# A change to a kernel

A Trainium2 kernel in Tile for eight cores. Each change is traced through the code before it is run; then its result is given, and at the end why.

## The reference

~~~python
import jax, jax.numpy as jnp
from jax import lax
import numpy as np
D_MODEL = 1024
BATCH = 1
SEQ = 256
DEPTH = 2
N_A_LAYERS = DEPTH // 2
N_B_LAYERS = DEPTH - N_A_LAYERS
D_FF = 2816
D_RNN = 1344
N_LRU_BLOCKS = 16
LRU_BLOCK = D_RNN // N_LRU_BLOCKS
CONV_WIDTH = 4
LRU_C = 8.0
N_HEADS = 16
HEAD_DIM = 64
D_ATTN = N_HEADS * HEAD_DIM
Q_BLOCK = 128
EPS = 1e-6
kernel_name = "yoco_rglru_forgetting_attention_macaron"
def rms_norm(x, g):
    xf = x.astype(jnp.float32)
    y = xf * lax.rsqrt(jnp.mean(xf * xf, axis=-1, keepdims=True) + EPS)
    return (y * g.astype(jnp.float32)).astype(x.dtype)
def swiglu(x, w_gate, w_up, w_down):
    return (jax.nn.silu(x @ w_gate) * (x @ w_up)) @ w_down
def causal_depthwise_conv(x, w, b):
    S = x.shape[1]
    xp = jnp.pad(x, ((0, 0), (CONV_WIDTH - 1, 0), (0, 0)))
    y = b
    for k in range(CONV_WIDTH):
        y = y + xp[:, k:k + S] * w[k]
    return y
def rg_lru(x, w_a, b_a, w_x, b_x, lam):
    Bn, S, _ = x.shape
    xb = x.reshape(Bn, S, N_LRU_BLOCKS, LRU_BLOCK)
    r = jax.nn.sigmoid(jnp.einsum('bsnc,ncd->bsnd', xb, w_a).reshape(Bn, S, D_RNN) + b_a)
    i = jax.nn.sigmoid(jnp.einsum('bsnc,ncd->bsnd', xb, w_x).reshape(Bn, S, D_RNN) + b_x)
    log_a = -LRU_C * r.astype(jnp.float32) * jax.nn.softplus(-lam.astype(jnp.float32))
    a = jnp.exp(log_a)
    u = jnp.sqrt(-jnp.expm1(2.0 * log_a)) * (i * x).astype(jnp.float32)
    def combine(c1, c2):
        a1, b1 = c1
        a2, b2 = c2
        return a1 * a2, a2 * b1 + b2
    _, h = lax.associative_scan(combine, (a, u), axis=1)
    return h.astype(x.dtype)
def recurrent_block(x, w_in, conv_w, conv_b, w_a, b_a, w_x, b_x, lam, w_out):
    gx = x @ w_in
    gate, rec = gx[..., :D_RNN], gx[..., D_RNN:]
    rec = causal_depthwise_conv(rec, conv_w, conv_b)
    rec = rg_lru(rec, w_a, b_a, w_x, b_x, lam)
    return (jax.nn.gelu(gate) * rec) @ w_out
def shared_kv(h, g, w_kv, w_f, b_f):
    Bn, S, _ = h.shape
    hn = rms_norm(h, g)
    kv = (hn @ w_kv).reshape(Bn, S, 2, N_HEADS, HEAD_DIM)
    k = kv[:, :, 0].transpose(0, 2, 1, 3)
    v = kv[:, :, 1].transpose(0, 2, 1, 3)
    log_f = jax.nn.log_sigmoid((hn @ w_f + b_f).astype(jnp.float32))
    c = jnp.cumsum(log_f, axis=1).transpose(0, 2, 1)
    return k, v, c
def forgetting_attention(xq, w_q, w_o, k, v, c):
    Bn, S, _ = xq.shape
    q = (xq @ w_q).reshape(Bn, S, N_HEADS, HEAD_DIM).transpose(0, 2, 1, 3) * (HEAD_DIM ** -0.5)
    outs = []
    for blk in range(S // Q_BLOCK):
        q0 = blk * Q_BLOCK
        end = q0 + Q_BLOCK
        logits = jnp.einsum('bhqd,bhkd->bhqk', q[:, :, q0:end], k[:, :, :end]).astype(jnp.float32)
        logits = logits + c[:, :, q0:end, None] - c[:, :, None, :end]
        qpos = q0 + jnp.arange(Q_BLOCK)
        kpos = jnp.arange(end)
        logits = jnp.where(kpos[None, :] <= qpos[:, None], logits, -jnp.inf)
        p = jax.nn.softmax(logits, axis=-1).astype(v.dtype)
        outs.append(jnp.einsum('bhqk,bhkd->bhqd', p, v[:, :, :end]))
    o = jnp.concatenate(outs, axis=2).transpose(0, 2, 1, 3).reshape(Bn, S, D_ATTN)
    return o @ w_o
def setup_float32(seed: int = 0) -> dict:
    key = jax.random.key(0)
    ks = iter(jax.random.split(key, 40))
    f32 = jnp.float32
    def nrm(shape, fan_in):
        return jax.random.normal(next(ks), shape, f32) * (fan_in ** -0.5)
    def gain(shape):
        return 1.0 + 0.05 * jax.random.normal(next(ks), shape, f32)
    def small(shape):
        return 0.02 * jax.random.normal(next(ks), shape, f32)
    L, NA, NB = DEPTH, N_A_LAYERS, N_B_LAYERS
    x = jax.random.normal(next(ks), (BATCH, SEQ, D_MODEL), f32)
    u = jax.random.uniform(next(ks), (NA, D_RNN), f32, minval=0.9, maxval=0.999)
    a0 = u ** (1.0 / LRU_C)
    rg_lambda = jnp.log(a0) - jnp.log1p(-a0)
    return {
        "x": x,
        "ffn1_pre_g": gain((L, D_MODEL)),
        "ffn1_w_gate": nrm((L, D_MODEL, D_FF), D_MODEL),
        "ffn1_w_up": nrm((L, D_MODEL, D_FF), D_MODEL),
        "ffn1_w_down": nrm((L, D_FF, D_MODEL), D_FF),
        "ffn1_post_g": gain((L, D_MODEL)),
        "mix_pre_g": gain((L, D_MODEL)),
        "mix_post_g": gain((L, D_MODEL)),
        "ffn2_pre_g": gain((L, D_MODEL)),
        "ffn2_w_gate": nrm((L, D_MODEL, D_FF), D_MODEL),
        "ffn2_w_up": nrm((L, D_MODEL, D_FF), D_MODEL),
        "ffn2_w_down": nrm((L, D_FF, D_MODEL), D_FF),
        "ffn2_post_g": gain((L, D_MODEL)),
        "rg_w_in": nrm((NA, D_MODEL, 2 * D_RNN), D_MODEL),
        "rg_conv_w": nrm((NA, CONV_WIDTH, D_RNN), CONV_WIDTH),
        "rg_conv_b": small((NA, D_RNN)),
        "rg_w_a": nrm((NA, N_LRU_BLOCKS, LRU_BLOCK, LRU_BLOCK), LRU_BLOCK),
        "rg_b_a": small((NA, D_RNN)),
        "rg_w_x": nrm((NA, N_LRU_BLOCKS, LRU_BLOCK, LRU_BLOCK), LRU_BLOCK),
        "rg_b_x": small((NA, D_RNN)),
        "rg_lambda": rg_lambda,
        "rg_w_out": nrm((NA, D_RNN, D_MODEL), D_RNN),
        "kv_norm_g": gain((D_MODEL,)),
        "w_kv": nrm((D_MODEL, 2 * D_ATTN), D_MODEL),
        "w_fgate": nrm((D_MODEL, N_HEADS), D_MODEL),
        "b_fgate": jax.random.uniform(next(ks), (N_HEADS,), f32, minval=1.0, maxval=4.0),
        "attn_w_q": nrm((NB, D_MODEL, D_ATTN), D_MODEL),
        "attn_w_o": nrm((NB, D_ATTN, D_MODEL), D_ATTN),
    }
def reference_float32(x, ffn1_pre_g, ffn1_w_gate, ffn1_w_up, ffn1_w_down, ffn1_post_g,
              mix_pre_g, mix_post_g,
              ffn2_pre_g, ffn2_w_gate, ffn2_w_up, ffn2_w_down, ffn2_post_g,
              rg_w_in, rg_conv_w, rg_conv_b, rg_w_a, rg_b_a, rg_w_x, rg_b_x, rg_lambda, rg_w_out,
              kv_norm_g, w_kv, w_fgate, b_fgate, attn_w_q, attn_w_o):
    h = x
    k = v = c = None
    for layer in range(DEPTH):
        if layer == N_A_LAYERS:
            k, v, c = shared_kv(h, kv_norm_g, w_kv, w_fgate, b_fgate)
        f = swiglu(rms_norm(h, ffn1_pre_g[layer]), ffn1_w_gate[layer], ffn1_w_up[layer], ffn1_w_down[layer])
        h = h + 0.5 * rms_norm(f, ffn1_post_g[layer])
        hn = rms_norm(h, mix_pre_g[layer])
        if layer < N_A_LAYERS:
            j = layer
            m = recurrent_block(hn, rg_w_in[j], rg_conv_w[j], rg_conv_b[j], rg_w_a[j], rg_b_a[j],
                                rg_w_x[j], rg_b_x[j], rg_lambda[j], rg_w_out[j])
        else:
            j = layer - N_A_LAYERS
            m = forgetting_attention(hn, attn_w_q[j], attn_w_o[j], k, v, c)
        h = h + rms_norm(m, mix_post_g[layer])
        f = swiglu(rms_norm(h, ffn2_pre_g[layer]), ffn2_w_gate[layer], ffn2_w_up[layer], ffn2_w_down[layer])
        h = h + 0.5 * rms_norm(f, ffn2_post_g[layer])
    return h
_drawn_inputs = setup_float32
def setup_float32(seed=0):
    import zlib
    import numpy as np
    out = dict(_drawn_inputs(seed))
    spreads = {}
    factors = {'rg_b_a': 8.0, 'rg_b_x': 8.0}
    for name, (base, spread) in spreads.items():
        noise = np.random.default_rng([zlib.crc32(name.encode()), seed]).standard_normal(out[name].shape)
        drawn = base * np.exp(spread * noise) if base else spread * noise
        out[name] = __import__('jax').numpy.asarray(drawn.astype(out[name].dtype))
    for name, factor in factors.items():
        out[name] = (out[name] * factor).astype(out[name].dtype)
    return out
def setup_inputs():
    return {k: jnp.asarray(v).astype(jnp.bfloat16) for k, v in setup_float32(0).items()}
def reference(**inputs):
    out = reference_float32(**{k: v.astype(jnp.float32) for k, v in inputs.items()})
    return jax.tree.map(lambda v: v.astype(jnp.bfloat16), out)
~~~

## The kernel

This version passes the check below. Parts that the changes do not touch are left out, as marked.

~~~python
import ml_dtypes
import numpy as np
from concourse import mybir
import concourse.bass as bass
from concourse.masks import make_identity
BF = mybir.dt.bfloat16
F32 = mybir.dt.float32
I32 = mybir.dt.int32
ALU = mybir.AluOpType
AF = mybir.ActivationFunctionType
AX = mybir.AxisListType
NCORE = 8
SEQ = 256
D = 1024
KD = D // 128
FF = 2816 // NCORE
FT = [0, 128, 224]
RN = 1344
RC = RN // NCORE
LB = 84
NCH = 4
T = SEQ // NCH
TO = T // NCORE
EPS = 1e-6
RM = 1597163007.0
RK = 0.41845249106775806
RS = -3.192782686806177
RC0 = 4.582501825809571
ALLG = [list(range(8))]
SYNC = mybir.DependencyInfo(mybir.DependencyClass.Sync, mybir.DependencyReason.DATA)
def input_shard_spec():
    A = ("core_a", "core_b", "hbm")
# ... lines 33 to 52 left out
def kernel(tc, ins, outs):
    nc = tc.nc
    out = outs[0]
    with (
        tc.sbuf_pool(name="w", bufs=1) as wp,
        tc.sbuf_pool(name="s", bufs=2) as sp,
        tc.sbuf_pool(name="r", bufs=1) as rp,
        tc.psum_pool(name="pm", bufs=5) as pm,
        tc.psum_pool(name="psm", bufs=3) as psm,
    ):
        K = Kernel(tc, ins, out, wp, sp, rp, pm, psm)
        K.build()
class Kernel:
    def __init__(self, tc, ins, out, wp, sp, rp, pm, psm):
        self.tc, self.nc, self.ins, self.out = tc, tc.nc, ins, out
        self.wp, self.sp, self.rp, self.pm, self.psm = wp, sp, rp, pm, psm
    def mm(self):
        return self.pm.tile([128, 512], F32, name="mm")
    def small(self, n):
        return self.psm.tile([128, 512], F32, name="sm")
    def dma(self, out, in_):
        inst = self.nc.sync.dma_start(out=out, in_=in_)
        if self.gate is not None:
            self.tc.add_manual_dep(inst.ins, self.gate.ins.name, SYNC, reason="pace the loads")
        return inst
    def ffn_tiles(self, name, l):
        wp = self.wp
        n = "f2b" if (name, l) == ("ffn2", 1) else name
        W = [wp.tile([128, KD, FF], BF, name=f"{n}g"), wp.tile([128, KD, FF], BF, name=f"{n}u"),
             wp.tile([128, 3, D], BF, name=f"{n}d")]
        self.nc.gpsimd.memset(W[2][0:32, 2], 0.0)
        return W
    def ffn_pieces(self, name, l, W, n=2):
# ... lines 86 to 90 left out
        ps = []
# ... lines 92 to 96 left out
        return ps
    def pump(self, n, gate):
        self.gate = gate
        for _ in range(n):
            if self.pieces:
                self.pieces.pop(0)()
        self.gate = None
    def build(self):
        nc, tc, ins, wp, sp = self.nc, self.tc, self.ins, self.wp, self.sp
        self.gate = None
        nc.scalar.add_instruction(mybir.InstLoadActFuncSet(act_func_set_id=6, name=nc.get_next_instruction_name()))
        self.ident = wp.tile([128, 128], BF, name="ident")
        make_identity(nc, self.ident[:])
        xs = wp.tile([128, 2, D], BF, name="xs")
        xv = ins["x"][0].rearrange("(a p) d -> p a d", p=128)
        gB = wp.tile([128, D], BF, name="gB")
# ... lines 113 to 115 left out
        crow = wp.tile([8, RC], BF, name="crow")
# ... lines 117 to 126 left out
        NG = 16
        grow = wp.tile([NG, D], BF, name="grow")
        nc.gpsimd.memset(grow[:], 0.0)
        bf2 = wp.tile([33, 1], BF, name="bf2")
        nc.gpsimd.memset(bf2[:], 0.0)
        self.onesD = wp.tile([128, 128], BF, name="onesD")
        nc.vector.memset(self.onesD[:], 1.0 / D)
        hi = float(np.float32(EPS / KD).astype(ml_dtypes.bfloat16))
        self.ones2 = wp.tile([2, 128], BF, name="ones2")
        nc.vector.memset(self.ones2[:], 1.0)
        self.epsr = wp.tile([2, 3 * KD * TO], BF, name="epsr")
# ... lines 138 to 147 left out
        xo = wp.tile([NCH * TO, D], BF, name="xo")
# ... lines 149 to 151 left out
        win = wp.tile([128, KD, 384], BF, name="win")
        nc.gpsimd.memset(win[:, :, 2 * RC:], 0.0)
        wv_ = ins["rg_w_in"][0].rearrange("(k p) (h f) -> p k h f", p=128, h=2)
        wa = wp.tile([97, 2, 128], BF, name="wa")
        wx = wp.tile([97, 2, 128], BF, name="wx")
        dg = wp.tile([97, 4, 2, 128], BF, name="dg")
# ... lines 158 to 160 left out
        wout = wp.tile([LB, 2, D], BF, name="wout")
        def rgsmall():
            for t_, nm, bn in ((wa, "rg_w_a", "rg_b_a"), (wx, "rg_w_x", "rg_b_x")):
                self.dma(t_[0:LB, :, 0:LB], ins[nm][0].rearrange("n c d -> c n d"))
                self.dma(t_[96:97, :, 0:LB], ins[bn][:, :].rearrange("o (n c) -> o n c", n=2))
            self.dma(dg[96:97, 0, :, 0:LB], ins["rg_conv_b"][:, :].rearrange("o (n c) -> o n c", n=2))
        rgp = [lambda h=h: self.dma(win[:, :, h * RC:h * RC + RC], wv_[:, :, h, bass.ds(pid * RC, RC)]) for h in (1, 0)]
        rgp += [rgsmall, lambda: self.dma(wout[:], ins["rg_w_out"][0].rearrange("(n c) d -> c n d", n=2))]
        wkv = wp.tile([128, KD, 2, 128], BF, name="wkv")
        kvv = ins["w_kv"][:, :].rearrange("(k p) (h f) -> p k h f", p=128, h=2)
        wf2 = wp.tile([128, KD, 2], BF, name="wf2")
        wf = wp.tile([128, KD, 33], BF, name="wf")
        nc.gpsimd.memset(wf[:], 0.0)
        wq = wp.tile([128, KD, 128], BF, name="wq")
        wo = wp.tile([128, D], BF, name="wo")
        def fgate():
            self.dma(wf2[:], ins["w_fgate"][:, :].rearrange("(k p) f -> p k f", p=128))
            self.dma(bf2[0:1, :], ins["b_fgate"][0:1].unsqueeze(0))
            self.dma(bf2[32:33, :], ins["b_fgate"][1:2].unsqueeze(0))
            nc.gpsimd.tensor_copy(out=wf[:, :, 0:1], in_=wf2[:, :, 0:1])
            nc.gpsimd.tensor_copy(out=wf[:, :, 32:33], in_=wf2[:, :, 1:2])
            nc.gpsimd.tensor_copy(out=self.bfc[:], in_=bf2[:])
        self.mask = wp.tile([128, 128], BF, name="mask")
# ... lines 184 to 194 left out
        NS = len(stages)
# ... lines 196 to 198 left out
        for s in range(NS):
            for c in range(NCH):
                self.rx[s, c] = wp.tile([128, NCORE, KD, TO], BF, name=f"rx{s}_{c}")
                shared.append(self.rx[s, c][:])
                if s < NS - 1:
                    self.ev[s, c] = wp.tile([128, NCORE, KD, TO], BF, name=f"ev{s}_{c}")
                    shared.append(self.ev[s, c][:])
        self.evr = {}
        for s in range(NS - 1):
            if stages[s + 1] == "ffn":
                for c in range(NCH):
                    self.evr[s, c] = wp.tile([128, NCORE, TO], F32, name=f"evr{s}_{c}")
                    shared.append(self.evr[s, c][:])
        for c in range(NCH):
            self.ev["kv", c] = wp.tile([128, NCORE, KD, TO], BF, name=f"evkv_{c}")
            shared.append(self.ev["kv", c][:])
        self.og = [wp.tile([T, D], BF, name=f"og{c}") for c in range(NCH)]
# ... lines 216 to 219 left out
        self.gpre = [("mix_pre_g", 0), ("ffn2_pre_g", 0), ("ffn1_pre_g", 1), ("mix_pre_g", 1), ("ffn2_pre_g", 1), None]
        E = mybir.EngineType
        with tc.collective(replica_groups=ALLG, shared_outs=shared, sems=len(shared)) as cc:
            self.cc = cc
            self.semi = 0
            N = NS * NCH
            def body(i):
                s, c = divmod(i, NCH)
                if s == 0:
                    rhs = lambda k: self.xnT[:, k, c * T:(c + 1) * T]
                else:
                    rhs = lambda k: self.ev[s - 1, c][:, :, k, :]
                return getattr(self, stages[s])(s, c, Ws[s] if stages[s] == "ffn" else None, rhs)
# ... lines 233 to 243 left out
    def startup(self, xs, gB, crow):
        nc, wp, sp = self.nc, self.wp, self.sp
        self.xnT = wp.tile([128, KD, SEQ], BF, name="xnT")
        ss = wp.tile([128, 2], F32, name="ss0")
        rs = wp.tile([128, 2], F32, name="rs0")
        xg = wp.tile([128, 2, D], BF, name="xg")
        for i in range(2):
            junk = self.rp.tile([128, D], BF, name="junk")
            nc.scalar.activation(junk[:], xs[:, i], AF.Square, scale=1.0 / 32.0, accum_out=ss[:, i:i + 1])
        cT = self.cT = wp.tile([LB, 2, 8], F32, name="cT")
        ps = self.psm.tile([128, 2, 8], BF, name="sm")
# ... lines 255 to 258 left out
        warm = self.warm = wp.tile([1, 2], F32, name="warm")
        nc.vector.memset(warm[:], 0.0)
        nc.scalar.activation(warm[:], warm[:], AF.Tanh)
        for i in range(2):
            nc.vector.tensor_scalar(out=ss[:, i:i + 1], in0=ss[:, i:i + 1], scalar1=EPS, scalar2=None, op0=ALU.add)
            ops = self.rsqrt_ops(rs[:, i:i + 1], ss[:, i:i + 1], [128, 1], f"x{i}")
            ops[0]()
            nc.vector.tensor_tensor(out=xg[:, i], in0=xs[:, i], in1=gB[:], op=ALU.mult)
            for op in ops[1:]:
                op()
            dgl = wp.tile([128, 128], BF, name=f"dgl{i}")
            nc.vector.tensor_scalar(out=dgl[:], in0=self.ident[:], scalar1=rs[:, i:i + 1], scalar2=RK, op0=ALU.mult, op1=ALU.mult)
            for hf in range(2):
                ps = self.pm.tile([128, 4, 128], F32, name="mm")
                for k in range(4):
                    kk = hf * 4 + k
                    nc.tensor.matmul(ps[:, k, :], lhsT=xg[:, i, kk * 128:(kk + 1) * 128], rhs=dgl[:], start=True, stop=True)
                dst = self.xnT[:, hf * 4:hf * 4 + 4, i * 128:(i + 1) * 128]
                if hf == 0:
                    nc.scalar.copy(out=dst, in_=ps[:])
                else:
                    nc.vector.tensor_copy(out=dst, in_=ps[:])
        self.rec = wp.tile([97, 2, SEQ + 3], BF, name="rec")
        self.xc = wp.tile([97, 2, SEQ], BF, name="xc")
        self.hs = wp.tile([LB, 2, SEQ], F32, name="hs")
        self.kaug = wp.tile([97, 2, SEQ], BF, name="kaug")
        self.qaug = wp.tile([97, 2, SEQ], BF, name="qaug")
        self.ones33 = wp.tile([33, SEQ], F32, name="ones33")
        self.v = wp.tile([T, NCH, 128], BF, name="v")
        self.z = wp.tile([33, SEQ], F32, name="z")
        self.bfc = wp.tile([33, 1], F32, name="bfc")
        for t_ in (self.rec, self.xc, self.kaug, self.qaug):
            nc.gpsimd.memset(t_[:], 0.0)
        for o in (self.rec[96:97], self.xc[96:97], self.qaug[64:65], self.qaug[96:97], self.ones33[:]):
            nc.gpsimd.memset(o, 1.0)
    def startup2(self, grow, xo):
        nc, wp, sp = self.nc, self.wp, self.sp
        NO = NCH * TO
        self.h = [wp.tile([128, KD, TO], F32, name=f"h{c}") for c in range(NCH)]
        ps = self.psm.tile([128, KD, NO], BF, name="sm")
        for k in range(KD):
            nc.tensor.transpose(ps[:, k, :], xo[:, k * 128:(k + 1) * 128], self.ident[:NO, :NO])
        for c in range(NCH):
            nc.vector.tensor_copy(out=self.h[c][:], in_=ps[:, :, c * TO:(c + 1) * TO])
        gT = wp.tile([128, KD, 16], F32, name="gT")
        ps = self.psm.tile([128, KD, 16], BF, name="sm")
        for k in range(KD):
            nc.tensor.transpose(ps[:, k, :], grow[:, k * 128:(k + 1) * 128], self.ident[:16, :16])
        nc.vector.tensor_scalar(out=gT[:], in0=ps[:], scalar1=RK, scalar2=None, op0=ALU.mult)
        for nm in ("ffn1_post_g", "ffn2_post_g"):
            i = self.gidx[nm]
# ... lines 310 to 315 left out
    def lam(self, crow):
# ... lines 317 to 319 left out
        sp_ = wp.tile([LB, 2], F32, name="spl")
        e_ = wp.tile([LB, 2], F32, name="spe")
# ... lines 322 to 324 left out
        nc.vector.tensor_scalar(out=sp_[:], in0=lam, scalar1=-1.0, scalar2=0.0, op0=ALU.mult, op1=ALU.max)
        nc.vector.tensor_tensor(out=sp_[:], in0=sp_[:], in1=e_[:], op=ALU.add)
        self.m4 = wp.tile([LB, 3, 2], F32, name="m4")
        for i, f in enumerate((-4.0, -8.0, 4.0)):
            nc.vector.tensor_scalar(out=self.m4[:, i], in0=sp_[:], scalar1=f, scalar2=None, op0=ALU.mult)
    def next_sem(self):
        self.semi += 1
        return self.cc.sems[self.semi - 1]
    def a2a(self, dst, src):
        sem = self.next_sem()
        inc = self.cc.remote_dma_broadcast_einops(dst[:].rearrange("p r d t -> p r (d t)"), src[:].rearrange("p s d t -> p s (d t)"),
                                                  remote_sem=sem, rearrange="R p S f -> S p R f")
        self.cc.wait_inc(sem, inc, acquire=[dst[:]])
    def gather(self, dst, src):
        sem = self.next_sem()
        inc = self.cc.remote_dma_broadcast_einops(dst[:].rearrange("p r d t -> p r (d t)"), src[:].rearrange("p d t -> p (d t)"),
                                                  remote_sem=sem, repeat="R p f -> S p R f")
        self.cc.wait_inc(sem, inc, acquire=[dst[:]])
    def step(self, new, old, first, second):
        nc, sp = self.nc, self.sp
        run = lambda g, ph: g[ph]() if g is not None and ph in g else None
        kind = self.kind(new)
        isrg = self.isrg = self.kind(old) == "rg"
        run(old, "old_pre")
        if kind == "rg":
            run(new, "A1")
            run(new, "A1b")
            run(new, "A2")
        elif kind == "ffn":
            run(new, "pre")
        if second is not None and second["gpre"] is None:
            self.finish(second["c"], second["hb"])
            second = None
        if first is not None:
            self.post_sum(first)
        if kind == "ffn":
            run(new, "A1")
        run(old, "tr")
        ops = []
        live = [p for p in (second, first) if p is not None]
        if first is not None:
            ops.append(lambda: nc.vector.tensor_tensor(out=first["fg"][:], in0=first["psf"][:], in1=self.gcol(first["gpost"]), op=ALU.mult))
        if second is not None:
            ops += self.post_gain(second)
        side = run(old, "early") or []
        if kind == "rg":
            run_ops = side
            for k, op in enumerate(run_ops):
                op()
                if k in (0, 2, 3) and len(ops) > (1 if first is not None else 0):
                    ops.pop()()
            side = []
            run(old, "mid")
            ops[:0] = run(new, "la")
        if live:
            nst = len(live)
            ps = self.psm.tile([128, nst, KD, TO], F32, name="sm")
            r = sp.tile([128, nst, TO], F32, name=f"rstd{nst}")
            ms = sp.tile([128, nst, TO], F32, name=f"ms{nst}")
            nc.tensor.matmul(ps[:], lhsT=self.ones2[:], rhs=self.epsr[:, :nst * KD * TO], start=True, stop=False, skip_group_check=True)
            for q, p in enumerate(live):
                nc.tensor.matmul(ps[:, q], lhsT=self.onesD[:], rhs=p["sq"][:], start=False, stop=True, skip_group_check=True)
                p["r1"] = r[:, q]
                p["r"] = r[:, q].unsqueeze(1).to_broadcast([128, KD, TO])
            ops.append(lambda: nc.vector.tensor_reduce(out=ms[:], in_=ps[:].rearrange("p q d t -> p q t d"), axis=AX.X, op=ALU.add))
            ops += self.rsqrt_ops(r[:], ms[:], [128, nst, TO], f"rq{nst}")
        run(old, "mid0")
        if kind == "att":
            run(new, "pre")
        if kind != "rg" and not isrg:
            run(old, "mid")
        for op in side[:2]:
            op()
        side = side[2:]
        nfill = len(ops) - 4
        more = (run(new, "chain") or []) + (run(old, "fill") or [])
        for k, op in enumerate(ops):
            op()
            if side:
                side.pop(0)()
            elif more and k >= nfill:
                more.pop(0)()
        for op in side + more:
            op()
        run(old, "filled")
        if second is not None:
            self.post_send(second)
        run(new, "sc")
        if first is not None:
            self.post_h(first)
        if kind != "rg":
            run(new, "A2")
        if kind != "rg" and isrg:
            run(old, "mid")
        if first is not None and first["gpre"] is not None:
            first["sq"] = sp.tile([128, KD, TO], BF, name="sq2")
            nc.scalar.activation(first["sq"][:], self.h[first["c"]][:], AF.Square)
        run(new, "A2d")
    def kind(self, g):
        return None if g is None else g["kind"]
    def rsqrt(self, y, x, shape, tag="rq"):
        for op in self.rsqrt_ops(y, x, shape, tag):
            op()
    def rsqrt_ops(self, y, x, shape, tag):
        nc, sp = self.nc, self.sp
        y0 = sp.tile(shape, F32, name=f"{tag}y")[:]
        e = sp.tile(shape, F32, name=f"{tag}e")[:]
        v = nc.vector
        return [
            lambda: v.tensor_scalar(out=y0.bitcast(I32), in0=x.bitcast(I32), scalar1=-0.5, scalar2=RM, op0=ALU.mult, op1=ALU.add),
            lambda: v.tensor_tensor(out=e, in0=y0, in1=y0, op=ALU.mult),
            lambda: v.tensor_tensor(out=e, in0=e, in1=x, op=ALU.mult),
            lambda: v.scalar_tensor_tensor(out=e, in0=e, scalar=RS, in1=e, op0=ALU.add, op1=ALU.mult),
            lambda: v.scalar_tensor_tensor(out=y, in0=e, scalar=RC0, in1=y0, op0=ALU.add, op1=ALU.mult),
        ]
    def gcol(self, g):
        return self.gT[:, :, self.gidx[g[0]] + g[1]].unsqueeze(2).to_broadcast([128, KD, TO])
    def new_post(self, s, c):
        return dict(s=s, c=c, gpost=self.gpost[s], gpre=self.gpre[s])
    def post_sum(self, p):
        nc, sp = self.nc, self.sp
        psf = p["psf"] = self.psm.tile([128, KD, TO], F32, name="sm")
        rx = self.rx[p["s"], p["c"]]
        for r in range(NCORE):
            nc.tensor.matmul(psf[:], lhsT=self.ident[:], rhs=rx[:, r], start=(r == 0), stop=(r == NCORE - 1))
        p["sq"] = sp.tile([128, KD, TO], BF, name="sq")
        nc.scalar.activation(p["sq"][:], psf[:], AF.Square)
        p["fg"] = sp.tile([128, KD, TO], F32, name="fg")
    def post_h(self, p):
        nc, sp = self.nc, self.sp
        h = self.h[p["c"]]
        fg = p["fg"]
        nc.vector.tensor_tensor(out=fg[:], in0=fg[:], in1=p["r"], op=ALU.mult)
        if p["gpre"] is None:
            p["hb"] = sp.tile([128, KD, TO], BF, name="hb")
            nc.vector.tensor_tensor(out=p["hb"][:], in0=h[:], in1=fg[:], op=ALU.add)
            return
        m = nc.vector.tensor_tensor(out=h[:], in0=h[:], in1=fg[:], op=ALU.add)
        if (p["s"], p["c"]) in self.evr:
            hn = sp.tile([128, KD, TO], BF, name="hn")
            m = nc.vector.tensor_tensor(out=hn[:], in0=h[:], in1=self.gcol(p["gpre"]), op=ALU.mult)
            self.gather(self.ev[p["s"], p["c"]], hn)
        if not self.isrg:
            self.pump(2, m)
    def post_gain(self, p):
        nc, sp = self.nc, self.sp
        h = self.h[p["c"]]
        ops = []
        if (p["s"], p["c"]) not in self.evr:
            p["hg"] = sp.tile([128, KD, TO], F32, name="hg")
            ops.append(lambda: nc.vector.tensor_tensor(out=p["hg"][:], in0=h[:], in1=self.gcol(p["gpre"]), op=ALU.mult))
        if p["s"] == 2:
            p["hk"] = sp.tile([128, KD, TO], F32, name="hk")
            gk = self.gT[:, :, 12].unsqueeze(2).to_broadcast([128, KD, TO])
            ops.append(lambda: nc.vector.tensor_tensor(out=p["hk"][:], in0=h[:], in1=gk, op=ALU.mult))
        return ops
    def post_send(self, p):
        nc, sp = self.nc, self.sp
        s, c = p["s"], p["c"]
        if (s, c) in self.evr:
            sem = self.next_sem()
            dst = self.evr[s, c]
            inc = self.cc.remote_dma_broadcast_einops(dst[:], p["r1"], remote_sem=sem, repeat="R p f -> S p R f")
            self.cc.wait_inc(sem, inc, acquire=[dst[:]])
        else:
            hn = sp.tile([128, KD, TO], BF, name="hn")
            nc.vector.tensor_tensor(out=hn[:], in0=p["hg"][:], in1=p["r"], op=ALU.mult)
            self.gather(self.ev[s, c], hn)
        if s == 2:
            hkn = sp.tile([128, KD, TO], BF, name="hkn")
            nc.vector.tensor_tensor(out=hkn[:], in0=p["hk"][:], in1=p["r"], op=ALU.mult)
            self.gather(self.ev["kv", c], hkn)
    def down(self, s, c, kt):
        nc, sp = self.nc, self.sp
        fs = sp.tile([128, NCORE, KD, TO], BF, name="fs")
        fv = fs[:].rearrange("p s d t -> p d s t")
        per = min(4, 512 // T)
        for b in range(KD // per):
            ps = self.pm.tile([128, per, T], F32, name="mm")
            for j in range(per):
                dt = b * per + j
                for i, (w, r) in enumerate(kt):
                    nc.tensor.matmul(ps[:, j], lhsT=w(dt), rhs=r, start=(i == 0), stop=(i == len(kt) - 1))
            m = nc.scalar.copy(out=fv[:, b * per:(b + 1) * per], in_=ps[:].rearrange("p d (s t) -> p d s t", s=NCORE))
        if s == 1:
            self.pump(2, m)
        self.a2a(self.rx[s, c], fs)
    def proj(self, tiles, rhs, halves=2):
        nc = self.nc
        n = KD // halves
        seen = set()
        for hf in range(halves):
            for bank, o, w in tiles:
                for k in range(hf * n, (hf + 1) * n):
                    st = bank not in seen
                    seen.add(bank)
                    m = nc.tensor.matmul(o, lhsT=w(k), rhs=rhs(k), start=st, stop=(k == KD - 1), skip_group_check=True)
        return m
    def ffn(self, s, c, W, rhs):
        nc, sp = self.nc, self.sp
        L = {}
        n = KD // 2
        def up(hf, which=(0, 1)):
            wg, wu, wd = W
            if "pg" not in L:
                L["pg"] = self.pm.tile([128, 3, T], F32, name="mm")
                L["pu"] = self.pm.tile([128, 3, T], F32, name="mm")
            for o, w in [((L["pg"], wg), (L["pu"], wu))[q] for q in which]:
                for j, f in enumerate(FT):
                    for k in range(hf * n, hf * n + n):
                        m = nc.tensor.matmul(o[:, j], lhsT=w[:, k, f:f + 128], rhs=rhs(k), start=(k == 0 and j == 0), stop=(k == KD - 1), skip_group_check=True)
            return m
        def a2():
            up(1)
            if s == 3:
                self.kv(c, L)
        def a2d():
            th = sp.tile([128, 3, T], BF, name="th")
            ac = L["ac"] = sp.tile([128, 3, T], BF, name="ac")
            cs = sp.tile([128, 3, T], BF, name="cs")
            if s == 0:
                nc.scalar.activation(th[:], L["pg"][:], AF.Tanh, scale=0.5)
                nc.vector.scalar_tensor_tensor(out=cs[:], in0=th[:], scalar=1.0, in1=L["pg"][:], op0=ALU.add, op1=ALU.mult)
                nc.vector.scalar_tensor_tensor(out=ac[:], in0=cs[:], scalar=0.5, in1=L["pu"][:], op0=ALU.mult, op1=ALU.mult)
            else:
                r2 = self.evr[s - 1, c][:].rearrange("p r t -> p (r t)").unsqueeze(1).to_broadcast([128, 3, T])
                gr = sp.tile([128, 3, T], F32, name="gr")
                nc.vector.tensor_tensor(out=gr[:], in0=L["pg"][:], in1=r2, op=ALU.mult)
                nc.scalar.activation(th[:], gr[:], AF.Tanh, scale=0.5)
                ur = sp.tile([128, 3, T], F32, name="ur")
                nc.vector.tensor_tensor(out=ur[:], in0=L["pu"][:], in1=r2, op=ALU.mult)
                nc.vector.scalar_tensor_tensor(out=cs[:], in0=gr[:], scalar=0.5, in1=ur[:], op0=ALU.mult, op1=ALU.mult)
                nc.vector.scalar_tensor_tensor(out=ac[:], in0=th[:], scalar=1.0, in1=cs[:], op0=ALU.add, op1=ALU.mult)
            if s == 3:
                if c == NCH - 1:
                    nc.scalar.add_instruction(mybir.InstLoadActFuncSet(act_func_set_id=6, name=nc.get_next_instruction_name()))
                    self.az = sp.tile([33, SEQ], F32, name="az")
                self.kv2(c, L)
                if c == NCH - 1:
                    self.zact(0)
        def dn():
            ac, wd = L["ac"], W[2]
            self.down(s, c, [((lambda dt, j=j: wd[:, j, dt * 128:(dt + 1) * 128]), ac[:, j]) for j in range(3)])
            if s == 3 and c < NCH - 1:
                self.kv3(c, L)
        if s == 3 and c == NCH - 1:
            return {"kind": "ffn", "pre": lambda: up(0, (0,)), "A1": lambda: up(0, (1,)), "A2": a2, "A2d": a2d, "mid0": lambda: self.zact(1),
                    "mid": dn, "fill": self.zsum, "filled": lambda: (self.zrows(), self.kv3(c, L))}
        return {"kind": "ffn", "pre": lambda: up(0, (0,)), "A1": lambda: up(0, (1,)), "A2": a2, "A2d": a2d, "mid": dn}
    def rg(self, s, c, W, rhs):
        nc, sp = self.nc, self.sp
        win = self.win
        c0 = c * T
        L = {}
        t = lambda nm, dt=F32: sp.tile([LB, 2, T], dt, name=nm)
        xc = self.xc
        def pre():
            pr = self.pm.tile([128, 2, T], F32, name="mm")
            self.proj([(0, pr[:, n], (lambda k, n=n: win[:, k, RC + n * LB:RC + n * LB + 128])) for n in range(2)], rhs, 1)
            nc.scalar.copy(out=self.rec[:LB, :, 3 + c0:3 + c0 + T], in_=pr[:LB])
        def a1b():
            pg = self.pm.tile([128, 2, T], F32, name="mm")
            self.proj([(0, pg[:, n], (lambda k, n=n: win[:, k, n * LB:n * LB + 128])) for n in range(2)], rhs, 1)
            pc = self.pm.tile([128, 2, T], F32, name="mm")
            for n in range(2):
                for k in range(4):
                    nc.tensor.matmul(pc[:, n], lhsT=self.dg[:, k, n, :], rhs=self.rec[:, n, c0 + k:c0 + k + T], start=(k == 0), stop=(k == 3))
            nc.scalar.copy(out=xc[:LB, :, c0:c0 + T], in_=pc[:LB])
            g = L["g"] = t("g", BF)
# ... lines 594 to 599 left out
        def a2():
            pz = self.pm.tile([128, 2, 2, T], F32, name="mm")
            for gi, w in enumerate((self.wa, self.wx)):
                for n in range(2):
                    nc.tensor.matmul(pz[:, gi, n], lhsT=w[:, n, :], rhs=xc[:, n, c0:c0 + T], start=True, stop=True)
            tz = L["tz"] = sp.tile([LB, 2, 2, T], F32, name="tz")
            nc.scalar.activation(tz[:], pz[:LB], AF.Tanh, scale=0.5)
        def mkla():
            la = t("la")
            spb = self.m4[:, 0].unsqueeze(2).to_broadcast([LB, 2, T])
            nc.vector.scalar_tensor_tensor(out=la[:], in0=L["tz"][:, 0], scalar=1.0, in1=spb, op0=ALU.add, op1=ALU.mult)
            tl, a2_, a = t("tl"), t("a2"), t("a")
            L.update(tl=tl, a2=a2_, a=a, la=la)
            nc.scalar.activation(tl[:], la[:], AF.Tanh, scale=-1.0)
            nc.scalar.activation(a2_[:], la[:], AF.Exp, scale=2.0)
            return []
        def chain():
            ix, w1 = L["ix"], L["w1"] = t("ix"), t("w1")
            return [lambda: nc.vector.scalar_tensor_tensor(out=ix[:], in0=L["tz"][:, 1], scalar=1.0, in1=xc[:LB, :, c0:c0 + T], op0=ALU.add, op1=ALU.mult),
                    lambda: nc.vector.scalar_tensor_tensor(out=w1[:], in0=L["a2"][:], scalar=1.0, in1=L["tl"][:], op0=ALU.add, op1=ALU.mult)]
        def a2d():
            nc.scalar.activation(L["a"][:], L["la"][:], AF.Exp)
            tg = L["tg"] = t("tg", BF)
            nc.scalar.activation(tg[:], L["g3"][:], AF.Tanh, scale=0.7978845608028654)
            nc.scalar.activation(tg[:], tg[:], AF.Identity, bias=1.0)
        def early():
            sq, u, y = t("sqw"), t("u"), t("y", BF)
            L["y"] = y
            ge, ix2 = L["ge"], L["ix2"]
            ops = self.rsqrt_ops(sq[:], L["w1"][:], [LB, 2, T], "rg")
            ops.append(lambda: nc.vector.scalar_tensor_tensor(out=u[:], in0=ix2[:], scalar=0.25 * RK, in1=sq[:], op0=ALU.mult, op1=ALU.mult))
            init = lambda n: 0.0 if c == 0 else self.hs[:, n, c0 - 1:c0]
            ops += [lambda n=n: nc.vector.tensor_tensor_scan(out=self.hs[:, n, c0:c0 + T], data0=L["a"][:, n], data1=u[:, n], initial=init(n), op0=ALU.mult, op1=ALU.add)
                    for n in range(2)]
            ops.append(lambda: nc.vector.tensor_tensor(out=y[:], in0=self.hs[:, :, c0:c0 + T], in1=ge[:], op=ALU.mult))
            return ops
        def pool():
            ge, ix2 = L["ge"], L["ix2"] = t("ge", BF), t("ix2")
            nc.gpsimd.tensor_tensor(out=ix2[:], in0=L["ix"][:], in1=L["w1"][:], op=ALU.mult)
            nc.gpsimd.tensor_tensor(out=ge[:], in0=L["tg"][:], in1=L["g"][:], op=ALU.mult)
        def dn():
            self.down(s, c, [((lambda dt, n=n: self.wout[:, n, dt * 128:(dt + 1) * 128]), L["y"][:, n]) for n in range(2)])
        return {"kind": "rg", "la": mkla, "chain": chain, "A1": pre, "A1b": a1b, "A2": a2, "A2d": a2d, "early": early, "old_pre": pool, "mid": dn}
    def kv(self, c, L):
        nc, sp = self.nc, self.sp
        c0 = c * T
        ev = self.ev["kv", c]
        pk = L["pk"] = self.pm.tile([128, 3, T], F32, name="mm")
        rhs = lambda k: ev[:, :, k, :]
        self.proj([(0, pk[:, 0], lambda k: self.wkv[:, k, 0, :]), (0, pk[:128, 2], lambda k: self.wkv[:, k, 1, :]), (0, pk[:33, 1], lambda k: self.wf[:, k, :])], rhs, halves=1)
    def kv2(self, c, L):
        nc, sp = self.nc, self.sp
        c0 = c * T
        pk = L["pk"]
        vT = L["vT"] = sp.tile([128, T], BF, name="vT")
        nc.vector.tensor_copy(out=vT[:], in_=pk[:, 2])
        for h in range(2):
            nc.scalar.copy(out=self.kaug[0:64, h, c0:c0 + T], in_=pk[64 * h:64 * h + 64, 0])
        nc.scalar.activation(self.z[:, c0:c0 + T], pk[:33, 1], AF.Identity, bias=self.bfc[:])
    def kv3(self, c, L):
        nc, sp = self.nc, self.sp
        pv = self.pm.tile([128, 128], BF, name="mm")
        nc.tensor.transpose(pv[:T], L["vT"][:], self.ident[:])
        nc.vector.tensor_copy(out=self.v[:, c], in_=pv[:T])
    def zact(self, part):
        nc, sp = self.nc, self.sp
        az = self.az
        if part == 0:
            nc.scalar.activation(az[:], self.z[:], AF.Abs)
        else:
            nc.scalar.activation(az[:], az[:], AF.Exp, scale=-1.0)
            nc.scalar.activation(az[:], az[:], AF.Ln, bias=1.0)
    def zsum(self):
        nc, sp = self.nc, self.sp
        nz = sp.tile([33, SEQ], F32, name="nz")
        cn = sp.tile([33, SEQ], F32, name="cn")
        hi = self.zhi = sp.tile([33, SEQ], BF, name="hi")
        lo = self.zlo = sp.tile([33, SEQ], BF, name="lo")
        v = nc.vector
        return [
            lambda: v.tensor_scalar(out=nz[:], in0=self.z[:], scalar1=-1.0, scalar2=0.0, op0=ALU.mult, op1=ALU.max),
            lambda: v.tensor_tensor(out=nz[:], in0=nz[:], in1=self.az[:], op=ALU.add),
            lambda: v.tensor_tensor_scan(out=cn[:], data0=self.ones33[:], data1=nz[:], initial=0.0, op0=ALU.mult, op1=ALU.add),
            lambda: v.tensor_copy(out=hi[:], in_=cn[:]),
            lambda: v.tensor_tensor(out=lo[:], in0=cn[:], in1=hi[:], op=ALU.subtract),
        ]
    def zrows(self):
        nc = self.nc
        for h in range(2):
            nc.scalar.copy(out=self.kaug[64:65, h, :], in_=self.zhi[32 * h:32 * h + 1])
            nc.vector.tensor_copy(out=self.kaug[96:97, h, :], in_=self.zlo[32 * h:32 * h + 1])
    def att(self, s, c, W, rhs):
        nc, sp = self.nc, self.sp
        c0 = c * T
        nk = c + 1
        n = nk * T
        L = {}
        def q():
            pq = self.pm.tile([128, T], F32, name="mm")
            self.proj([(0, pq[:], lambda k: self.wq[:, k, :])], rhs, halves=1)
            nc.scalar.mul(out=self.qaug[0:64, 0, c0:c0 + T], in_=pq[0:64], mul=0.125)
            nc.vector.tensor_scalar(out=self.qaug[0:64, 1, c0:c0 + T], in0=pq[64:128], scalar1=0.125, scalar2=None, op0=ALU.mult)
        def score():
            pS = L["pS"] = self.pm.tile([128, 2, n], F32, name="mm")
            for h in range(2):
                nc.tensor.matmul(pS[:T, h], lhsT=self.qaug[:, h, c0:c0 + T], rhs=self.kaug[:, h, 0:n], start=(h == 0), stop=False, skip_group_check=True)
                nc.tensor.matmul(pS[:T, h, c0:c0 + T], lhsT=self.ident[:T, :T], rhs=self.mask[:T, :T], start=False, stop=True, skip_group_check=True)
            nm = L["nm"] = sp.tile([T, 2], F32, name="nm")
            nc.vector.tensor_reduce(out=nm[:], in_=pS[:T], axis=AX.X, op=ALU.max, negate=True)
            p = L["p"] = sp.tile([T, 2, SEQ], BF, name="p")
            sm = L["sm"] = sp.tile([T, 2], F32, name="smx")
            for h in range(2):
                nc.scalar.activation(p[:, h, :n], pS[:T, h], AF.Exp, bias=nm[:, h:h + 1], accum_out=sm[:, h:h + 1])
        def norm():
            ri = sp.tile([T, 2], F32, name="ri")
            p = L["p"]
            ops = [lambda: nc.vector.reciprocal(out=ri[:], in_=L["sm"][:])]
            ops += [lambda h=h: nc.vector.tensor_scalar(out=p[:, h, :n], in0=p[:, h, :n], scalar1=ri[:, h:h + 1], scalar2=None, op0=ALU.mult) for h in range(2)]
            return ops
        def norm_now():
            for op in norm():
                op()
        def warm():
            if c == NCH - 1:
                nc.scalar.activation(self.warm[:], self.warm[:], AF.Tanh)
        def tr():
            p = L["p"]
            pt = self.pm.tile([128, 2, nk, T], BF, name="mm")
            for h in range(2):
                for kc in range(nk):
                    nc.tensor.transpose(pt[:T, h, kc, :], p[:, h, kc * T:(kc + 1) * T], self.ident[:T, :T])
            pT = L["pT"] = sp.tile([T, 2, NCH, T], BF, name="pT")
            nc.scalar.copy(out=pT[:, 0, :nk], in_=pt[:T, 0])
            nc.vector.tensor_copy(out=pT[:, 1, :nk], in_=pt[:T, 1])
        def pv():
            pT = L["pT"]
            po = self.pm.tile([128, T], F32, name="mm")
            for h in range(2):
                for kc in range(nk):
                    nc.tensor.matmul(po[64 * h:64 * h + 64, :], lhsT=self.v[:, kc, 64 * h:64 * h + 64], rhs=pT[:, h, kc, :], start=(kc == 0), stop=(kc == nk - 1))
            oT = L["oT"] = sp.tile([128, T], BF, name="oT")
            nc.scalar.copy(out=oT[:], in_=po[:])
        def dn():
            self.down(s, c, [(lambda dt: self.wo[:, dt * 128:(dt + 1) * 128], L["oT"][:])])
        return {"kind": "att", "old_pre": norm_now, "tr": tr, "pre": q, "mid0": pv, "mid": dn, "sc": score, "A2d": warm}
    def finish(self, c, hb):
        nc, sp = self.nc, self.sp
        ps = self.pm.tile([128, KD, 128], BF, name="mm")
        for k in range(KD):
            nc.tensor.transpose(ps[:TO, k, :], hb[:, k, :], self.ident[:])
        ob = self.rp.tile([TO, KD, 128], BF, name="ob")
        nc.scalar.copy(out=ob[:, 0:4], in_=ps[:TO, 0:4])
        nc.vector.tensor_copy(out=ob[:, 4:8], in_=ps[:TO, 4:8])
        sem = self.next_sem()
        o = self.og[c]
        inc = self.cc.remote_dma_broadcast_einops(o[:], ob[:].rearrange("t k f -> t (k f)"), remote_sem=sem, repeat="R t f -> S (R t) f")
        self.cc.wait_inc(sem, inc, acquire=[o[:]])
        nc.sync.dma_start(out=self.out[0, c * T:(c + 1) * T, :], in_=o[:])
~~~

## The check

Each version is built for the chip and then run in the instruction-level simulator with its race detector on. The run must end, and the outputs must be finite and agree with the reference within bounds. A version can fail by a data race, a semaphore race, a deadlock, NaN or inf, wrong values, a read of memory that it has not written, or a refusal by the build. The simulator fills memory that was never written with NaN and refuses most reads of bytes that still belong to an earlier tile. Tile gives a tile its slot at its first write; tiles of one tag take their slots in the order in which the code first writes them, while other ready work may be reordered; a deadlock over slots is found when the kernel is built.

## Change 1, to the kernel above

~~~diff
--- before.py
+++ after.py
@@ -343,83 +343,96 @@
     def step(self, new, old, first, second):
         nc, sp = self.nc, self.sp
         run = lambda g, ph: g[ph]() if g is not None and ph in g else None
-        kind = self.kind(new)
-        isrg = self.isrg = self.kind(old) == "rg"
+        kind, okind = self.kind(new), self.kind(old)
+        self.okind = okind
         run(old, "old_pre")
+        side = run(old, "early") or []
+        if second is not None and second["gpre"] is None:
+            self.finish(second["c"], second["hb"])
+            second = None
+        gain = self.post_gain(second) if second is not None else []
+        if second is not None and (second["s"], second["c"]) not in self.evr:
+            ops = self.mean_rsqrt([second])
+            ops[1:1] = gain
+            for op in ops:
+                op()
+                if side:
+                    side.pop(0)()
+            self.post_send(second)
+            second, gain = None, []
         if kind == "rg":
             run(new, "A1")
             run(new, "A1b")
             run(new, "A2")
         elif kind == "ffn":
             run(new, "pre")
-        if second is not None and second["gpre"] is None:
-            self.finish(second["c"], second["hb"])
-            second = None
+        elif kind == "att":
+            run(new, "pre")
+        if okind == "att":
+            for op in side:
+                op()
+            side = []
+            run(old, "tr")
         if first is not None:
             self.post_sum(first)
         if kind == "ffn":
             run(new, "A1")
-        run(old, "tr")
+        late_sc = kind == "att" and okind != "att"
+        if not late_sc:
+            run(new, "sc")
+        for op in side:
+            op()
+            if len(gain) > 0:
+                gain.pop(0)()
+        if kind == "rg":
+            run(old, "mid")
+            run(new, "la")
         ops = []
-        live = [p for p in (second, first) if p is not None]
         if first is not None:
             ops.append(lambda: nc.vector.tensor_tensor(out=first["fg"][:], in0=first["psf"][:], in1=self.gcol(first["gpost"]), op=ALU.mult))
-        if second is not None:
-            ops += self.post_gain(second)
-        side = run(old, "early") or []
-        if kind == "rg":
-            run_ops = side
-            for k, op in enumerate(run_ops):
-                op()
-                if k in (0, 2, 3) and len(ops) > (1 if first is not None else 0):
-                    ops.pop()()
-            side = []
+        ops += gain
+        run(old, "mid0")
+        live = [p for p in (second, first) if p is not None]
+        if live:
+            ops += self.mean_rsqrt(live)
+        if kind != "rg" and okind != "rg":
             run(old, "mid")
-            ops[:0] = run(new, "la")
-        if live:
-            nst = len(live)
-            ps = self.psm.tile([128, nst, KD, TO], F32, name="sm")
-            r = sp.tile([128, nst, TO], F32, name=f"rstd{nst}")
-            ms = sp.tile([128, nst, TO], F32, name=f"ms{nst}")
-            nc.tensor.matmul(ps[:], lhsT=self.ones2[:], rhs=self.epsr[:, :nst * KD * TO], start=True, stop=False, skip_group_check=True)
-            for q, p in enumerate(live):
-                nc.tensor.matmul(ps[:, q], lhsT=self.onesD[:], rhs=p["sq"][:], start=False, stop=True, skip_group_check=True)
-                p["r1"] = r[:, q]
-                p["r"] = r[:, q].unsqueeze(1).to_broadcast([128, KD, TO])
-            ops.append(lambda: nc.vector.tensor_reduce(out=ms[:], in_=ps[:].rearrange("p q d t -> p q t d"), axis=AX.X, op=ALU.add))
-            ops += self.rsqrt_ops(r[:], ms[:], [128, nst, TO], f"rq{nst}")
-        run(old, "mid0")
-        if kind == "att":
-            run(new, "pre")
-        if kind != "rg" and not isrg:
-            run(old, "mid")
-        for op in side[:2]:
-            op()
-        side = side[2:]
         nfill = len(ops) - 4
         more = (run(new, "chain") or []) + (run(old, "fill") or [])
         for k, op in enumerate(ops):
             op()
-            if side:
-                side.pop(0)()
-            elif more and k >= nfill:
+            if more and k >= nfill:
                 more.pop(0)()
-        for op in side + more:
+        for op in more:
             op()
         run(old, "filled")
         if second is not None:
             self.post_send(second)
-        run(new, "sc")
+        if late_sc:
+            run(new, "sc")
         if first is not None:
             self.post_h(first)
         if kind != "rg":
             run(new, "A2")
-        if kind != "rg" and isrg:
-            run(old, "mid")
+            if okind == "rg":
+                run(old, "mid")
         if first is not None and first["gpre"] is not None:
             first["sq"] = sp.tile([128, KD, TO], BF, name="sq2")
             nc.scalar.activation(first["sq"][:], self.h[first["c"]][:], AF.Square)
         run(new, "A2d")
+    def mean_rsqrt(self, live):
+        nc, sp = self.nc, self.sp
+        nst = len(live)
+        ps = self.psm.tile([128, nst, KD, TO], F32, name="sm")
+        r = sp.tile([128, nst, TO], F32, name=f"rstd{nst}")
+        ms = sp.tile([128, nst, TO], F32, name=f"ms{nst}")
+        nc.tensor.matmul(ps[:], lhsT=self.ones2[:], rhs=self.epsr[:, :nst * KD * TO], start=True, stop=False, skip_group_check=True)
+        for q, p in enumerate(live):
+            nc.tensor.matmul(ps[:, q], lhsT=self.onesD[:], rhs=p["sq"][:], start=False, stop=True, skip_group_check=True)
+            p["r1"] = r[:, q]
+            p["r"] = r[:, q].unsqueeze(1).to_broadcast([128, KD, TO])
+        red = lambda: nc.vector.tensor_reduce(out=ms[:], in_=ps[:].rearrange("p q d t -> p q t d"), axis=AX.X, op=ALU.add)
+        return [red] + self.rsqrt_ops(r[:], ms[:], [128, nst, TO], f"rq{nst}")
     def kind(self, g):
         return None if g is None else g["kind"]
     def rsqrt(self, y, x, shape, tag="rq"):
@@ -464,8 +477,8 @@
             hn = sp.tile([128, KD, TO], BF, name="hn")
             m = nc.vector.tensor_tensor(out=hn[:], in0=h[:], in1=self.gcol(p["gpre"]), op=ALU.mult)
             self.gather(self.ev[p["s"], p["c"]], hn)
-        if not self.isrg:
-            self.pump(2, m)
+        if self.okind == "ffn":
+            self.pump(1 if p["s"] in (0, 3) else 2, m)
     def post_gain(self, p):
         nc, sp = self.nc, self.sp
         h = self.h[p["c"]]
@@ -488,8 +501,9 @@
             self.cc.wait_inc(sem, inc, acquire=[dst[:]])
         else:
             hn = sp.tile([128, KD, TO], BF, name="hn")
-            nc.vector.tensor_tensor(out=hn[:], in0=p["hg"][:], in1=p["r"], op=ALU.mult)
+            m = nc.vector.tensor_tensor(out=hn[:], in0=p["hg"][:], in1=p["r"], op=ALU.mult)
             self.gather(self.ev[s, c], hn)
+            self.pump(1, m)
         if s == 2:
             hkn = sp.tile([128, KD, TO], BF, name="hkn")
             nc.vector.tensor_tensor(out=hkn[:], in0=p["hk"][:], in1=p["r"], op=ALU.mult)
@@ -506,8 +520,8 @@
                 for i, (w, r) in enumerate(kt):
                     nc.tensor.matmul(ps[:, j], lhsT=w(dt), rhs=r, start=(i == 0), stop=(i == len(kt) - 1))
             m = nc.scalar.copy(out=fv[:, b * per:(b + 1) * per], in_=ps[:].rearrange("p d (s t) -> p d s t", s=NCORE))
-        if s == 1:
-            self.pump(2, m)
+        if s in (1, 4):
+            self.pump(1, m)
         self.a2a(self.rx[s, c], fs)
     def proj(self, tiles, rhs, halves=2):
         nc = self.nc
@@ -698,7 +712,7 @@
             pq = self.pm.tile([128, T], F32, name="mm")
             self.proj([(0, pq[:], lambda k: self.wq[:, k, :])], rhs, halves=1)
             nc.scalar.mul(out=self.qaug[0:64, 0, c0:c0 + T], in_=pq[0:64], mul=0.125)
-            nc.vector.tensor_scalar(out=self.qaug[0:64, 1, c0:c0 + T], in0=pq[64:128], scalar1=0.125, scalar2=None, op0=ALU.mult)
+            nc.scalar.mul(out=self.qaug[0:64, 1, c0:c0 + T], in_=pq[64:128], mul=0.125)
         def score():
             pS = L["pS"] = self.pm.tile([128, 2, n], F32, name="mm")
             for h in range(2):
@@ -716,9 +730,6 @@
             ops = [lambda: nc.vector.reciprocal(out=ri[:], in_=L["sm"][:])]
             ops += [lambda h=h: nc.vector.tensor_scalar(out=p[:, h, :n], in0=p[:, h, :n], scalar1=ri[:, h:h + 1], scalar2=None, op0=ALU.mult) for h in range(2)]
             return ops
-        def norm_now():
-            for op in norm():
-                op()
         def warm():
             if c == NCH - 1:
                 nc.scalar.activation(self.warm[:], self.warm[:], AF.Tanh)
@@ -741,7 +752,7 @@
             nc.scalar.copy(out=oT[:], in_=po[:])
         def dn():
             self.down(s, c, [(lambda dt: self.wo[:, dt * 128:(dt + 1) * 128], L["oT"][:])])
-        return {"kind": "att", "old_pre": norm_now, "tr": tr, "pre": q, "mid0": pv, "mid": dn, "sc": score, "A2d": warm}
+        return {"kind": "att", "early": norm, "tr": tr, "pre": q, "mid0": pv, "mid": dn, "sc": score, "A2d": warm}
     def finish(self, c, hb):
         nc, sp = self.nc, self.sp
         ps = self.pm.tile([128, KD, 128], BF, name="mm")
~~~

### Trace

1. The hunks in order.
 - `step`, top: `self.isrg` becomes `self.okind`. `early` and `finish` move to the top. A second post that is not in `evr` gets its own `mean_rsqrt([second])` and is sent at once (tags `sm`, `rstd1`, `ms1`, `rq1y`, `rq1e`, `hn`).
 - `step`, middle: att `pre`, `tr` and `sc` run earlier, except that `late_sc` keeps `sc` late. The rg `early` ops share their loop with `gain`.
 - `mean_rsqrt`: the old inline block, moved into a method.
 - `post_h`: pumps 1 or 2 pieces, only when the old group is ffn.
 - `post_send`: pumps 1 after the `hn` write.
 - `down`: pumps 1 for s in (1, 4).
 - `q`: the second head's scaling moves from VectorE to ScalarE.
 - att: `norm` changes from `old_pre` to `early`.

2. The pipeline distance. The driving loop is left out. `body` reads `ev[s - 1, c]`, written four bodies earlier. In the passing code rg `A1` precedes `post_send(second)`, so that send belongs to an earlier step. This fits old = i-1, first = i-2, second = i-3. The stages read as ffn, rg, ffn, ffn, att, ffn: s=3 holds kv, and `gpre` is None at s=5. `evr` then covers s = 1, 2, 4, and early sends cover s = 0 and 3.

3. Does the early send read something not yet written? `mean_rsqrt([second])` reads `p["sq"]`, the `sq2` tile written near the end of the previous step, while it was first. `post_gain` reads `h[c]`, updated by that step's `post_h`. `hg` is created by `post_gain`, and `ops[1:1] = gain` writes it before `post_send` reads it. `p["r"]` is set inside `mean_rsqrt`, and its five rsqrt ops all run in the loop. For s=2, which is in `evr`, the `hk` op stays in `gain`, enters `ops += gain`, and runs before the late `post_send`. Every read follows its write.

4. Slots of the changed tags, two per tag in `sp` and three banks for `sm`. In step 5 (second = body 2, first = body 3), the early `sm` tile ends at its reduce, which is emitted at once. `psf` ends at the fg multiply and the second mean tile at its reduce. `rstd1` is taken by second, then by first; the first is last used by `post_send`'s `hn` multiply, the other by `post_h`. `hn` is released after its gather. No later writer must run before an earlier tile's last reader, so no slot cycle follows. The `epsr` slice for one post is 64 of its 192 columns.

5. The rg `early` list, run by hand. It has 5 rsqrt ops, u, two scans and y: 9 ops. In step 5, the early send has reduce, hg and 5 rsqrt ops: 7 ops, so 7 side ops leave in order. `for op in side:` runs the other 2 before `run(old, "mid")`, whose lhs/rhs need `y`. In step 7, second is body 4 in `evr`, and all 9 run in that loop. In step 8 the new kind is ffn; `mid` runs once, under `if okind == "rg"`. `old_pre` still creates `ge` and `ix2` before `early` reads them from `L`. `la` returns an empty list after emitting its work, so dropping the list loses nothing.

6. Could the transpose read unnormalised probabilities? With an old att group, `early` returns the reciprocal and two scalings. Step 17 pops them in the early-send loop; step 20 has second = body 17 in `evr`, so they run in `if okind == "att":` before `run(old, "tr")`. `p` is complete before `tr` either way.

7. Scores moved early. In step 16, old is ffn s=3, c=3, and `zrows` plus the last `kv3` come from `filled`. There `late_sc` is true and `sc` follows `filled`. From step 17 the key rows already exist and `pre` has written `qaug`. In step 16 the ops are fg, reduce and five rsqrt, so `nfill` is 3. Four of the five `zsum` ops run beside them and the fifth in `for op in more`, all before `zrows`.

8. PSUM tiles of tag `mm`, five banks. Step 17: `pq`, `pt`, `pS`, `po`, then two from `down`, each read by ops emitted right after its writes. Step 20: `pg` and `pu` stay until `A2d`, leaving three banks for `pt`, `po` and the two of `down`. Steps 13 to 15: `pg`, `pu`, two from `down`, one `pv`, then `pk`; the `down` and `pv` readers precede `pk`. `pu` gets its slot at its first write in `A1`, now after `pt`, which ScalarE and VectorE copy out without needing `pu`. No cycle shows.

9. Legality of the new ScalarE operand. `nc.scalar.mul(out=self.qaug[0:64, 1, ...], in_=pq[64:128]` reads fp32 PSUM and writes bf16 SBUF. The Trainium skill's PSUM page allows ScalarE reads at element alignment and restricts only narrow writes into PSUM. Both ranges start at 32-partition quadrants, and `kv2` makes the same partition move on ScalarE.

10. Do weights still arrive before use? Pieces run in list order, so fewer pumps could leave a tile unwritten at its first read. Cumulative pumps inside the steps, new against old:
 - before `A1` of step 4: 4 against 4 from the pumps inside the steps. Steps 2 and 3 give 1 and 2, and the early send of step 4 gives 1.
 - before step 8: 10 against 12.
 - before `mid` of step 9: 11 against 14.
 - before step 12: 17 against 20, then 19 before its `kv`.
 - before `pre` of step 16: 25 against 28.
 - before step 20: 31 against 38.

11. Is that enough? `rgp` has 4 printed entries, and rg `A1`, `A1b` and `A2` need the first three. The bodies of `ffn_pieces` and the list assembly are left out. With its default `n=2`, a reading of two pieces per tensor gives 6 per ffn: 4+6 = 10 before step 8. Another 6 gives 16 before step 12, the two kv pieces make 18 before `kv`, then wq and wo make 20, and the last ffn 26 against 31. Under that reading every need is met. The printed lines show no shortfall.

12. Semaphores. Each transfer still takes one fresh `next_sem()`, and the number of `gather`, `a2a` and `evr` sends is unchanged. Every core runs the same new order. `wait_inc(..., acquire=[dst[:]])` still ties each receive to its readers. Moving a send earlier does not share a semaphore between two transfers.

13. Weighing. No unordered access, slot cycle or illegal operand came out of the trace. The riskiest new access is the read of s=2 weights at step 8 after the slower pumping; the 10 pumps reached through `self.pump(1, m)` in `post_send` and `down` cover the plausible list. The remaining doubt is the unseen piece list. The forecast is that the version passes.

Verdict before the run: it passes the check (chance of passing: 82 in 100).

### Result

The version passed the check.

## Why change 1 passed

A near version gave wrong values:

~~~text
AssertionError: relative error 1.557842e-01 > 2e-2
assert 0.15578418041437614 < 0.02
~~~

From that version to this one:

~~~diff
--- before.py
+++ after.py
@@ -369,4 +369,5 @@
         elif kind == "att":
             run(new, "pre")
+        if okind == "att":
             for op in side:
                 op()
@@ -377,6 +378,4 @@
         if kind == "ffn":
             run(new, "A1")
-        if kind != "att":
-            run(old, "tr")
         late_sc = kind == "att" and okind != "att"
         if not late_sc:
~~~

The easiest thing to break was the order in which a softmax chunk is normalised and then transposed. `norm` now comes back from `early` as three deferred ops, the reciprocal and two scalings that rewrite `p` in place, and `tr` copies `p` into `pT`. Program order fixes which value `tr` sees, because Tile keeps the dependencies of the order written.

At step 20 the new group is ffn and the old one is the last att chunk. `second` (body 17, s=4) is in `evr`, so the early-send loop pops none of the three ops. The line `if okind == "att":` drains `side` before `run(old, "tr")`, whatever the new kind is.

The near version put the drain and `tr` under `elif kind == "att":`, and ran `tr` for other kinds at `if kind != "att":` after `A1`. For att followed by att it behaves the same. At step 20 it transposes `p` first, and `for op in side:` scales `p` afterwards, too late for `pT`. The last 64 of 256 rows then use exponentials never divided by their sum. These values are finite, ordered and wrong, which fits `relative error 1.557842e-01 > 2e-2`. The message names no tensor, so the link is by the lines that differ. The deciding rule, normalise before the transpose reads, comes from the code.

On a chip. No chip run of this version is shown, and a pass in the simulator leaves that open.

The trace in hindsight. Step 6 decided it: it found that at step 20 the early-send loop does not run, and that `if okind == "att":` applies the reciprocal and both scalings before `tr`. The near version breaks exactly that order.

Step 10 is false in this figure: "before step 20: 31 against 38". The old kernel gains 2 at each of steps 16 to 19 from 28, which is 36; the 31 recounts correctly. Step 13 also credits all 10 counted pumps before step 8 to `post_send` and `down`: those give four and three, and the other three come from `post_h` in steps 2 to 4.

Step 2 inferred the stages and pipeline distance, and step 11 guessed the piece counts, because the lines that would show them are left out. The pass settles that the slower pumping still delivers the weights in this run, and that no slot cycle arose. Step 13 named the weight reads as riskiest; the near run points to step 6's ordering.

To carry over. When an in-place update becomes a list of deferred ops, follow every pairing of old and new stage kinds, including the last chunk before the stage changes, and check that the list is drained before the first reader of the buffer.
